# A change to a kernel

A Trainium2 kernel in raw Bass. Each change is traced through the code before it is run; then its result is given, and at the end why.

## The inputs

From the reference program:

~~~python
D_MODEL = 1024
BATCH = 1
SEQ = 512
DEPTH = 2
N_HEADS = 16
N_KV_HEADS = 2
HEAD_DIM = 64
GROUP = N_HEADS // N_KV_HEADS
ROT_DIM = HEAD_DIM // 4
ROPE_THETA = 500000.0
WINDOW = 128
BLOCK = 128
CONV_CH = D_MODEL // 2
CONV_WIDTH = 31
D_FF = -(-(8 * D_MODEL) // (3 * 256)) * 256
EPS = 1e-6
Q_W = N_HEADS * HEAD_DIM
KV_W = N_KV_HEADS * HEAD_DIM
IN_W = Q_W + 2 * KV_W + 2 * CONV_CH + 2 * D_MODEL
SPLITS = tuple(int(s) for s in np.cumsum([Q_W, KV_W, KV_W, CONV_CH, CONV_CH, D_MODEL])[:])
DEPTH_2 = 1
CHUNK = 128
RET_HEADS = 4
RET_DK = 128
RET_DV = 256
RET_QK_W = RET_HEADS * RET_DK
RET_V_W = RET_HEADS * RET_DV
SGU_GROUPS = 4
SGU_W = 1024
SGU_GW = SGU_W // SGU_GROUPS
D_FF_2 = 2816
CONV_W = 3
ROPE_BASE = 10000.0
IN_SPLITS = (RET_QK_W, RET_QK_W, RET_V_W, RET_V_W, SGU_W, SGU_W, D_MODEL, D_MODEL)
IN_W_2 = sum(IN_SPLITS)
_drawn_inputs = setup_inputs
def setup_inputs(seed=0):
    out = dict(first_inputs(seed))
    for name, value in second_inputs(seed + 1).items():
        if name != "x":
            out[name + "_2"] = value
    return out
def setup_inputs(seed=0):
    import zlib
    import numpy as np
    out = dict(_drawn_inputs(seed))
    spreads = {}
    factors = {'norm_mix': 3.009,
     'q_norm': 8.0,
     'k_norm': 8.0,
     'sinks': 18.089,
     'conv_ln_g': 3.41,
     'conv_ln_b': 3.681,
     'sgu_ln_b_2': 20.338,
     'b_spatial_2': 19.359,
     'conv_b_2': 4.06,
     'sgu_ln_g_2': 5.611,
     'g_post_mix_2': 3.79,
     'g_pre_ffn_2': 3.029,
     'g_post_ffn_2': 4.334}
    for name, (base, spread) in spreads.items():
        noise = np.random.default_rng([zlib.crc32(name.encode()), seed]).standard_normal(out[name].shape)
        drawn = base * np.exp(spread * noise) if base else spread * noise
        out[name] = __import__('jax').numpy.asarray(drawn.astype(out[name].dtype))
    for name, factor in factors.items():
        out[name] = (out[name] * factor).astype(out[name].dtype)
    return out
~~~

## The kernel

This version passes the check below. Parts that the changes do not touch are left out, as marked.

~~~python
from contextlib import ExitStack, contextmanager
import itertools
import concourse.bass as bass
from concourse import mybir
import numpy as np
ALU = mybir.AluOpType
ACT = mybir.ActivationFunctionType
F32 = mybir.dt.float32
F32R = mybir.dt.float32r
P = 128
D = 1024
T = 512
KT = D // P
TB = T // P
# ... lines 15 to 18 left out
CT = CONV_CH // P
PADW = T + 32
FF = 2816
FT = FF // P
EPS = 1e-6
# ... lines 24 to 27 left out
CH = 2048
# ... lines 29 to 40 left out
S_SV, S_U, S_SGU, S_RET, S_AR, S_RO, S_OUT, S_UP, S_DOWN = 4, 4, 8, 12, 4, 4, 4, 22, 11
# ... lines 42 to 46 left out
PLAIN = tuple(range(KEPT, FT)) + tuple(range(2 * BLOCK, KEPT))
DOWN_STEPS = ((False, 0), (False, 1), (True, 0), (True, 1), (False, 2), (True, 2), (False, 3), (True, 3))
RING, N_SPOTS = 8, 7
DOWN_CHUNKS = tuple(n for blocks, _ in DOWN_STEPS for n in ((7,) if blocks else (4, 3)))
DOWN_ENDS = tuple(itertools.accumulate(DOWN_CHUNKS))
# ... lines 52 to 57 stand in the diff
C_N = 384
A_QN, A_KN, A_SINK, A_CW, A_CB, A_LG, A_LB, A_GF, A_GN = 0, 1, 2, 18, 142, 146, 150, 154, 162
A_N = 170
B_G0, B_GP, B_GF, B_GO, B_DL, B_CV = 0, 8, 16, 24, 32, 40
B_N = B_CV + 8 * FT
# ... lines 63 to 68 left out
        if sem.name not in self.counts:
# ... lines 70 to 90 left out
        self.eng, self.sem, self.base, self.n = eng, sem, 0, 0
    def up(self, by=1):
        self.n += by
        return by
    def skip(self, by=1):
        self.n += by
    def next(self, by=1):
        self.n += by
        return self.base + self.n
    def now(self, back=0):
        return self.base + (self.n - back)
def program(nc, W, X, CONST, PARL, PARS, ROPE1, ROPE2, SGT, DIST, GOUT, OUT, strides):
    with ExitStack() as ctx:
        def sb(name, shape, dt=F32):
            return ctx.enter_context(nc.sbuf_tensor(name, shape, dt))
        def phase(*tensors):
            made = []
            with ExitStack() as inner:
                for name, shape, dt in tensors:
                    made.append(inner.enter_context(nc.sbuf_tensor(name, shape, dt)))
            return made
# ... lines 112 to 117 stand in the diff
        sumh = sb("sum_hi", [P, T], F32R)
        parl = sb("parl", [P, A_N])
        pars = sb("pars", [P, B_N])
        rstd = sb("rstd", [P, T])
        ssr, sqr = phase(("sum_lo", [P, T], F32R), ("square_lo", [P, 2, T], F32R))
        ssum = sb("ssum", [P, T])
        sq = sb("sq", [P, 2, T])
        tA = sb("tA", [P, T + 2])
        tB = sb("tB", [P, T + 2])
        tC = sb("tC", [P, T])
        tD = sb("tD", [P, T])
        mx = sb("row_max", [P, 8])
# ... lines 130 to 133 left out
        rt = sb("rstd_col", [P, TB])
        mv = sb("mean_var", [P, TB, 2])
        sm = sb("small", [P, 6, 8])
# ... lines 137 to 142 stand in the diff
        xl = sb("in_lo", [P, KT, T], F32R)
        _, _, w3 = phase(("act_hi__", [P, FT, T], F32), ("act__", [P, FT - 2, T], F32), ("w_third_sum", [P, 2, CH // 4], F32))
        acth, actl = phase(("act_hi", [P, FT, T], F32R), ("act_lo", [P, FT, T], F32R))
        _, actf = phase(("act_hi_", [P, FT, T], F32R), ("act", [P, FT, T], F32))
        early = [P, 3, KT // 2, T // 2]
        erh, erl = phase(("early_hi", early, F32R), ("early_lo", early, F32R))
        _, erf = phase(("early_hi_", early, F32R), ("early", early, F32))
        (ga, y, apad, qr, _, kd, _, va, _, pr, pt, _, rope1) = phase(
# ... lines 151 to 167 left out
        _, _, _, yh, yl = phase(
            ("u_gelu_", [P, KT, T], F32), ("sv_hi_", [P, TB, D], F32), ("sv_lo_", [P, TB, D], F32),
            ("y_hi", [P, KT, T], F32R), ("y_lo", [P, KT, T], F32R))
        (msgu, og, dtab, rope2, rqh, rql, rkh, rkl, rvh, rvl, rph, rpl, rqs, rks, rqx) = phase(
# ... lines 172 to 175 left out
            ("q_turned", [P, T], F32), ("k_turned", [P, T], F32), ("q_swapped", [P, T], F32))
        _, _, dist = phase(("msgu_d", [P, KT, T], F32), ("og_d", [P, KT // 2, T], F32), ("dist", [P, 2, DWIN], F32))
# ... lines 178 to 183 stand in the diff
        mm = [psum("mm0", [P, T]), psum("mm1", [P, T])]
        sp = [psum("sp0", [P, 4, 256]), psum("sp1", [P, 4, 256])]
# ... lines 186 to 188 left out
        def sem(name):
            return ctx.enter_context(nc.semaphore(name))
# ... lines 191 to 200 left out
        s_raw = [sem("raw_loaded0"), sem("raw_loaded1")]
        s_front = [sem("front_half_loaded0"), sem("front_half_loaded1")]
        s_whi = sem("w_hi_ready")
        s_w = sem("w_ready")
        s_mm = sem("tile_ready")
        s_half = sem("half_done")
# ... lines 207 to 210 left out
        s_val = sem("vector_value")
# ... lines 212 to 217 left out
        s_sqv = sem("square_for_vector")
# ... lines 219 to 245 left out
        s_do = sem("vector_own")
# ... lines 247 to 254 left out
        s_gout = sem("output_scale_loaded")
        s_xt = sem("x_row_bank_ready")
# ... lines 257 to 266 left out
        s_a3 = [sem("third_sum_by_dma0"), sem("third_sum_by_dma1")]
        s_sm = sem("strassen_product_ready")
# ... lines 269 to 274 stand in the diff
            return og[:, 2 * hd + b // 2, b % 2 * DV:b % 2 * DV + DV]
        kv_rows = [slice(kv * HD, (kv + 1) * HD) for kv in range(2)]
        TH = T // 2
        gout = sq[:, :, :].rearrange("p a t -> p (a t)")
        up_banks = [(mm[0][:], mm[1][:]), (spf[0][:, 0:T], spf[0][:, T:2 * T])]
        four = (*up_banks[0], *up_banks[1])
# ... lines 281 to 286 stand in the diff
        ems, kt, kr, ks = (ga[:, k, :] for k in range(4, KT))
        LEAD = TAPS - 1
        def tile(t, m, lo=0, hi=T):
            if isinstance(m, int):
                return t[:, m, lo:hi]
            return t[:, bass.ds(m, 1), lo:hi].rearrange("p a t -> p (a t)")
        def col(t, c):
            return t[:, c:c + 1] if isinstance(c, int) else t[:, bass.ds(c, 1)]
        def r32(ap):
            return ap.bitcast(F32)
        HK = KT // 2
# ... lines 298 to 343 left out
        def _(e):
            L = Loops(e, "sp", strides)
            w_free, raw_q, k_in, k_turned = (L.count(s) for s in (s_w, s_qr, s_kr, s_kt))
# ... lines 347 to 357 left out
            def load(n, slot, cols=CH):
                e.wait_ge(s_w, w_free.next())
                e.dma_start(raw[:, slot, 0:cols],
                            W[bass.ds(n, 1), :, 0:cols].rearrange("a p c -> (a p) c")).then_inc(s_raw[slot], 16)
            def stage(n0, pairs, cols=(CH, CH)):
                with L.loop(0, pairs) as i:
                    for c in range(2):
                        load(n0 + i * 2 + c, c, cols[c])
# ... lines 366 to 388 left out
            with L.loop(0, DEPTH) as l:
# ... lines 390 to 418 left out
                def pair_weights(n_pair, slot, free, free_third):
                    e.wait_ge(s_so, free)
                    for cs, told in ((slice(2 * OP, CH), s_front[slot]), (slice(0, 2 * OP), s_raw[slot])):
                        e.dma_start(raw[:, slot, cs],
                                    W[bass.ds(n_pair, 1), :, cs].rearrange("a p c -> (a p) c")).then_inc(told, 16)
                    e.wait_ge(s_so, free_third)
                    e.dma_start(w3[:, slot, :], W[bass.ds(n_pair, 1), :, A21].rearrange("a p c -> (a p) c")).then_inc(s_w3[slot], 16)
                for slot in range(2):
                    e.dma_start(w3[:, slot, :],
                                W[bass.ds(n + (gate_up + slot), 1), :, A21].rearrange("a p c -> (a p) c")).then_inc(s_w3[slot], 16)
# ... lines 429 to 459 left out
            load(n + 2, 0)
            load(n + 3, 1)
            for hd in range(RH):
                for i, (to, src, told) in enumerate(((rqx, tA, s_sw), (ssum, tB, s_sk))):
                    e.wait_ge(s_mmf, DEPTH * L_MM + 8 + 8 + 8 + 16 + 2 + 4 * hd + i + 1)
                    swap_halves(to[:], src[:, 0:T], told)
                for c in range(4 + 3 * hd, 7 + 3 * hd):
# ... lines 467 to 480 stand in the diff
        @block.gpsimd
        def _(e):
# ... lines 483 to 485 left out
            guess, scale = L.count(s_qx), L.count(s_qn)
            begun = [L.count(s_w3[0]), L.count(s_w3[1])]
            raws = [L.count(s_raw[0]), L.count(s_raw[1])]
# ... lines 489 to 491 left out
            def sums_by_dma(l, p):
                a, n = p % 2, l * L_CHUNKS + GATE_UP + p
                raws[a].skip(16)
                if p < 2:
                    e.wait_ge(s_raw[a], raws[a].now())
                else:
                    e.wait_ge(s_front[a], fronts[a].next(16))
                e.dma_start(raw[:, a, A21], W[n:n + 1, :, A22].rearrange("a p c -> (a p) c"),
                            accum_op=ALU.add).then_inc(s_a1[a], 16)
                e.wait_ge(s_w3[a], begun[a].next(16))
                e.dma_start(w3[:, a, :], W[n:n + 1, :, A11].rearrange("a p c -> (a p) c"),
                            accum_op=ALU.add).then_inc(s_a3[a], 16)
            def add_squares():
                e.wait_ge(s_zs, zeroed.next())
                for k in range(KT - 1):
# ... lines 507 to 509 left out
                    e.tensor_tensor(ssum[:], ssum[:], sq[:, k % 2, :], ALU.add).then_inc(s_sum, added.up())
                sq_in.skip(1)
                added.skip(1)
            def q_scale():
# ... lines 514 to 522 left out
                e.tensor_tensor(r, r, t, ALU.mult).then_inc(s_qn, scale.up())
# ... lines 524 to 532 left out
            for l in range(0, DEPTH):
# ... lines 534 to 538 left out
                for r in raws:
# ... lines 540 to 542 left out
                for p in range(FT):
                    sums_by_dma(l, p)
# ... lines 545 to 550 stand in the diff
            whi_out, tiles, half, taken = L.count(s_whi), L.count(s_mm), L.count(s_half), L.count(s_mmf)
            raws = [L.count(s_raw[0]), L.count(s_raw[1])]
# ... lines 553 to 557 left out
            high, sums = L.count(s_sh), L.count(s_ds)
# ... lines 559 to 563 left out
            probs, sqv = L.count(s_p), L.count(s_sqv)
# ... lines 565 to 567 left out
            def prep(slot, cols=CH, after_half=False):
                e.wait_ge(s_raw[slot], raws[slot].next(16))
                if after_half:
                    e.wait_ge(s_half, half.next())
                else:
                    e.wait_ge(s_mm, tiles.now())
                e.activation(whi[:, slot, 0:cols], raw[:, slot, 0:cols], ACT.Copy).then_inc(s_whi, whi_out.up())
            def prep_out(c):
                e.wait_ge(s_raw[c % 2], raws[c % 2].next(16))
                e.wait_ge(s_mm, tiles.now())
                e.activation(wo[:, c, 0, :], raw[:, c % 2, :], ACT.Copy).then_inc(s_whi, whi_out.up())
            def prep_part(slot, cs):
                e.activation(whi[:, slot, cs], raw[:, slot, cs], ACT.Copy).then_inc(s_whi, whi_out.up())
            def inverse_root(src, dst, signal=None):
                e.activation(src, src, ACT.Ln).then_inc(s_ao, own.up())
                e.wait_ge(s_ao, own.now())
                told = signal or fn
                e.activation(dst, src, ACT.Exp, scale=-0.5).then_inc(told.sem, told.up())
            def hi(dst, src, scale=1.0):
                e.activation(dst, src, ACT.Copy, scale=scale).then_inc(s_fn, fn.up())
            def square(src, k):
                e.activation(tile(sq, k), src, ACT.Square).then_inc(s_sq, sq_out.up())
# ... lines 590 to 592 left out
            def head_root():
                e.wait_ge(s_msf, misc_taken.next())
                e.activation(ks, kt, ACT.Ln).then_inc(s_ao, own.up())
# ... lines 596 to 604 left out
            def exps(s, h):
# ... lines 606 to 609 left out
                for n in range(TB):
# ... lines 611 to 613 left out
                    last = e.activation(p, p, ACT.Exp, bias=ng[:, j:j + 1], accum_out=ls[:, j:j + 1])
                last.then_inc(s_e, ex.up())
            def normalise(h):
                e.wait_ge(s_rl, dens.next())
                for n in range(TB):
                    p = pr[:, h, n, (P if n == 0 else 0):256]
                    last = e.activation(p, p, ACT.Copy, scale=rl[:, 4 * h + n:4 * h + n + 1])
# ... lines 621 to 1064 left out
            def v_take(hd, b):
                e.wait_ge(s_mm, tiles.next())
                e.activation(values(hd, b), mm[b % 2][:, 0:DV], ACT.Copy, scale=rt[:, b:b + 1],
                             accum_out=mv[:, b, 0:1]).then_inc(s_vt, v_out.up())
# ... lines 1069 to 1149 left out
            def square_half(src, m, hs):
                e.activation(sq[:, m % 2, hs], src[:, m, hs], ACT.Square).then_inc(s_sqv, sqv.up())
# ... lines 1152 to 1154 left out
            def new_x(m, hs, dst):
                e.wait_ge(s_val, val.next())
                hi(xh[:, m, hs], x[:, m, hs], pars[:, B_GF + m:B_GF + m + 1])
                e.activation(dst, x[:, m, hs], ACT.Square).then_inc(s_sqv, sqv.up())
# ... lines 1159 to 1182 left out
            hi(sumh[:], ssum[:])
# ... lines 1184 to 1186 left out
            inverse_root(tD[:], rstd[:])
# ... lines 1188 to 1190 left out
            def gelu():
                taken.skip(2)
# ... lines 1193 to 1204 stand in the diff
                    e.activation(xr[:, b, d * T:d * T + T], bank, ACT.Copy).then_inc(s_xe, 1)
            for i in range(0, S_UP // 2 - 1):
# ... lines 1207 to 1211 left out
            act_high(FT - 2)
            for b in range(1, TB):
                x_rows(b)
# ... lines 1215 to 1233 stand in the diff
            whi_in, w_out, tiles, taken = L.count(s_whi), L.count(s_w), L.count(s_mm), L.count(s_mmf)
            misc, misc_taken, fn, val = L.count(s_ms), L.count(s_msf), L.count(s_fn), L.count(s_val)
# ... lines 1236 to 1239 left out
            raw_q, sums, means, scale, dens = (L.count(s) for s in (s_qr, s_hs, s_hm, s_qn, s_rl))
            o_in, o_taken, gate, gel, par = (L.count(s) for s in (s_o, s_of, s_ga, s_gel, s_par))
            fin, sqv, swaps, k_swaps, k_out = (L.count(s) for s in (s_fin, s_sqv, s_sw, s_sk, s_kr))
# ... lines 1243 to 1260 left out
            TT, TS, STT = e.tensor_tensor, e.tensor_scalar, e.scalar_tensor_tensor
# ... lines 1262 to 1264 left out
            def prep(slot, cols=CH, first=0):
                e.wait_ge(s_whi, whi_in.next())
                TT(wlo[:, slot, first:cols], raw[:, slot, first:cols], r32(whi[:, slot, first:cols]),
                   ALU.subtract).then_inc(s_w, w_out.up())
            def prep_out(c):
                e.wait_ge(s_whi, whi_in.next())
                TT(wo[:, c, 1, :], raw[:, c % 2, :], r32(wo[:, c, 0, :]), ALU.subtract).then_inc(s_w, w_out.up())
            def take(dst, bank, op_in=None):
                e.wait_ge(s_mm, tiles.next())
                TT(dst, four[bank], rstd[:] if op_in is None else op_in, ALU.mult).then_inc(s_mmf, taken.up())
            def mean_square(n, dst):
                e.wait_ge(s_ms, misc.next())
                TS(dst, mi[:], 1.0 / n, EPS, ALU.mult, ALU.add).then_inc(s_msf, misc_taken.up())
# ... lines 1278 to 1282 left out
            def lo(dst, src, hi_, out=None):
                e.wait_ge(s_fn, fn.next())
                told = out or sub
                TT(dst, src, r32(hi_), ALU.subtract).then_inc(told.sem, told.up())
# ... lines 1287 to 1357 left out
            for l in range(0, DEPTH):
                input_norm(ems, zero=False)
                at, tapped = [0], [0] * CT
# ... lines 1361 to 2064 left out
            TT(ssr[:, first], ssum[:, first], r32(sumh[:, first]), ALU.subtract).then_inc(s_rot, rot.up())
# ... lines 2066 to 2085 left out
            e.wait_ge(s_sqv, sqv.next(KT))
            for n in (KT // 2, KT // 4):
                step(TT(z[:, 0:n, second], z[:, 0:n, second], z[:, n:2 * n, second], ALU.add))
            TT(ssum[:, second], z[:, 0, second], z[:, 1, second], ALU.add).then_inc(s_val, val.up())
# ... lines 2090 to 2093 left out
            lo(ssr[:], ssum[:], sumh[:], rot)
            mean_square(D, tD[:])
# ... lines 2096 to 2098 left out
            def take_up(src, bank):
                e.wait_ge(s_mm, tiles.next())
                TT(src[:, 1:T + 1], bank, rstd[:], ALU.mult).then_inc(s_mmf, taken.up())
            def three_taps(b, src, dst):
                e.wait_ge(s_mmf, taken.now())
# ... lines 2104 to 2121 stand in the diff
                    gated_conv(i * 2 + c, b0 + (B_CV + 8 * c), c)
            gated_conv(FT - 2, B_CV + 8 * (FT - 2), 0)
            take_up(tA, up_banks[1][0])
# ... lines 2125 to 2148 stand in the diff
            w_in, tiles, half, taken = L.count(s_w), L.count(s_mm), L.count(s_half), L.count(s_mmf)
            misc, misc_taken, inp, sub, rot = (L.count(s) for s in (s_ms, s_msf, s_in, s_sub, s_rot))
# ... lines 2151 to 2161 left out
            def mm3(out, ah, al, bh, bl, first, last, **kw):
                if out.shape[-1] == 256:
                    out, bh, bl = (t[:, ::-1] for t in (out, bh, bl))
                MM(out, ah, bh, start=first, stop=False, **kw)
                MM(out, ah, bl, start=False, stop=False, **kw)
                return MM(out, al, bh, start=False, stop=last, **kw)
            def product(bank, slot, at, hi_, lo_, ks, ready=None, first=True, last=True):
                for j, k in enumerate(ks):
                    if ready is not None:
                        e.wait_ge(ready.sem, ready.next())
# ... lines 2172 to 2175 left out
            def out_tile(bank, slot, at, hi_, lo_, n_k, ready=None):
                e.wait_ge(s_mmf, taken.next())
                product(bank, slot, at, hi_, lo_, range(n_k), ready).then_inc(s_mm, tiles.up())
# ... lines 2179 to 2221 left out
            def pair(hi_, lo_, ready=None, norm=False):
# ... lines 2223 to 2229 left out
            def plain_part(p, n):
                bank = down_bank(p)
# ... lines 2232 to 2344 left out
            def gated_pair(p):
                a = p % 2
                last = p == FT - 1
# ... lines 2348 to 2369 left out
            def attend(s):
# ... lines 2371 to 2377 left out
                for n in range(TB):
                    w0 = P if n == 0 else 0
                    qt = slice(n * P, (n + 1) * P)
                    kb = slice(max(n - 1, 0) * P, (n + 1) * P)
# ... lines 2382 to 2482 left out
            def token_major(slot, bank, b, ready=None, free=taken):
                e.wait_ge(free.sem, free.next())
                ts = slice(b * P, (b + 1) * P)
                for k in range(KT):
                    if ready is not None:
                        e.wait_ge(ready.sem, ready.next())
                    ws = slice(256 * k, 256 * k + 256)
# ... lines 2490 to 2492 left out
            def wide(slot, b, ready=None, parts=False):
                ts = slice(b * P, (b + 1) * P)
                for j in range(KT // 2):
# ... lines 2496 to 2500 left out
                    ws = slice(T * j, T * j + T)
# ... lines 2502 to 2547 left out
            def retain(hd):
# ... lines 2549 to 2561 left out
                for mb in range(TB):
                    cs = slice(mb * P, (mb + 1) * P)
# ... lines 2564 to 2570 left out
                for d, dst in ((0, ob[:]), (1, spf[0][:, 0:T])):
                    for mb in range(TB):
                        cs = slice(d * P, (d + 1) * P)
# ... lines 2574 to 2632 left out
            e.wait_ge(s_w, w_in.next())
# ... lines 2634 to 2643 left out
            e.wait_ge(s_w, w_in.next())
# ... lines 2645 to 2654 left out
            for j, ks in ((2, range(KT - 3, KT)), (3, range(KT))):
                up_half(j, second, ks).then_inc(s_mm, tiles.up())
            with L.loop(1, S_UP // 2):
                for c, pair_of in enumerate(up_banks):
                    e.wait_ge(s_w, w_in.next())
                    for d, bank in enumerate(pair_of):
                        e.wait_ge(s_mmf, taken.next())
                        half_product(bank, whi[:, c, :], wlo[:, c, :], CH // 2 * d,
                                     slice(0, T)).then_inc(s_mm, tiles.up())
            def turn_x(b):
                left, right = rows[b]
# ... lines 2666 to 2669 left out
                for m in range(KT):
                    bank = (left, right)[m // TB]
# ... lines 2672 to 2712 stand in the diff
    i = np.arange(P)
    j = np.arange(256)
# ... lines 2715 to 2717 left out
def rope_tables(theta, rot, width):
    half = rot // 2
# ... lines 2720 to 2738 left out
def kernel(**inputs):
# ... lines 2740 to 2742 left out
    W = np.zeros((N_CHUNKS, P, CH), np.float32)
    at = [0]
# ... lines 2745 to 2752 left out
        W[at[0]] = m[:, c0:c0 + 256].reshape(KT, P, 256).transpose(1, 0, 2).reshape(P, CH)
# ... lines 2754 to 2800 left out
        all_tiles(a["w_out"][l], OUT_ORDER)
# ... lines 2802 to 2815 left out
    q0, k0, v0, g0, us0, sv0, ar0, as0 = (int(o) for o in offs)
# ... lines 2817 to 2820 left out
    all_tiles(w[:, as0:as0 + D])
    all_tiles(a["w_sgu_o_2"])
    for h in range(RH):
        tiles_chunk((w, q0 + h * DK), (w, k0 + h * DK))
        columns_chunk(w, v0 + h * DV)
        tiles_chunk((w, g0 + h * DV), (w, g0 + h * DV + P))
    all_tiles(w[:, ar0:ar0 + D])
# ... lines 2828 to 2836 stand in the diff
    pars[:, B_GO:B_GO + KT] = by_tile(a["g_post_ffn_2"])
    pars[:, B_G0:B_G0 + KT] = by_tile(a["norm_mix"][0])
    pars[:, B_DL:B_DL + 2 * RH] = np.broadcast_to(a["ret_decay_logit_2"].reshape(-1), (P, 2 * RH))
    cv = np.concatenate([a["conv_w_2"], a["conv_b_2"][None]], 0)
    pars[:, B_CV:] = cv.reshape(4, 2, FT, P).transpose(3, 2, 1, 0).reshape(P, 8 * FT)
    sgt = np.zeros((P, 2 * D + 2 * SGU_G * P), np.float32)
    sgt[:, 0:D] = np.broadcast_to(a["sgu_ln_g_2"], (P, D))
    sgt[:, D:2 * D] = np.broadcast_to(a["sgu_ln_b_2"], (P, D))
    sgt[:, 2 * D:2 * D + SGU_G * P] = np.broadcast_to(a["b_spatial_2"].reshape(-1), (P, SGU_G * P))
    sgt[:, 2 * D + SGU_G * P:] = a["w_spatial_2"].transpose(2, 0, 1).reshape(P, SGU_G * P)
# ... lines 2847 to 2852 left out
    for _ in range(2):
        nc = bacc.Bacc("TRN2", target_bir_lowering=False, num_devices=1)
        args = [nc.dram_tensor(f"in_{n}_dram", v.shape, F32, kind="ExternalInput").ap() for n, v in arrays.items()]
        args.append(nc.dram_tensor("out_0_dram", (P, TB, D), F32, kind="ExternalOutput").ap())
# ... lines 2857 to 2860 left out
~~~

## The check

Each version is built for the chip and then run in the instruction-level simulator with its race detector on. The run must end, and the outputs must be finite and agree with the reference within bounds. A version can fail by a data race, a semaphore race, a deadlock, NaN or inf, wrong values, a read of memory that it has not written, or a refusal by the build. The simulator fills memory that was never written with NaN and refuses most reads of bytes that still belong to an earlier tile.

## Change 1, to the kernel above

~~~diff
--- before.py
+++ after.py
@@ -52,6 +52,10 @@
 D_SPOTS = DOWN_ENDS[-1]
 BLOCK_AT = (0, 3, 3, 3, 1, 2, 0)
 UP_FREES = (0, 1, 3, 4, 5, 6, 2, 7)
+ROW_K, ROW_BLOCK = 6, 8
+ROW_USES = 20
+ROW_A11, ROW_S1, ROW_A12, ROW_S2, ROW_S4, ROW_S3, ROW_A22, ROW_AGAIN = 3, 5, 7, 9, 11, 13, 15, 17
+ROW_ORDER = (2, 3, 0, 1)
 S_CHUNKS = S_SV + S_U + S_SGU + S_RET + S_AR + S_RO + S_OUT + S_UP + S_DOWN
 N_CHUNKS = DEPTH * L_CHUNKS + S_CHUNKS
 C_ID, C_MASK = 0, 128
@@ -112,6 +116,8 @@
         raw = sb("w_raw", [P, 2, CH])
         whi = sb("w_hi", [P, 2, CH], F32R)
         wlo = sb("w_lo", [P, 2, CH], F32R)
+        op2h, op2l = phase(("row_operand2_hi", [P, ROW_BLOCK, T // 2], F32R),
+                           ("row_operand2_lo", [P, ROW_BLOCK, T // 2], F32R))
         x = sb("x", [P, KT, T])
         cst = sb("cst", [P, C_N])
         onr = sb("ones", [P, 2, P], F32R)
@@ -137,6 +143,8 @@
         lg = sb("log_gamma", [P, 8])
         qs = sb("q_scale", [P, 3, 8])
         sb("to_512_bytes", [P, 92])
+        op0h, op0l = phase(("row_operand0_hi", [P, ROW_BLOCK, T // 2], F32R),
+                           ("row_operand0_lo", [P, ROW_BLOCK, T // 2], F32R))
         zr, xr = phase(("z_rows", [P, TB, D], F32), ("x_rows", [P, TB, D], F32))
         xh = sb("in_hi", [P, KT, T], F32R)
         (xf,) = phase(("in_sum", [P, KT, T], F32))
@@ -178,6 +186,10 @@
         _, _, ogh, ogl, ar = phase(
             ("msgu_", [P, KT, T], F32), ("og_", [P, KT, T], F32), ("og_hi", [P, KT, T], F32R),
             ("og_lo", [P, KT, T], F32R), ("sig_ar", [P, KT, T], F32))
+        a6h, a6l, af, chain, op1h, op1l = phase(
+            ("act_first_hi", [P, ROW_K, T], F32R), ("act_first_lo", [P, ROW_K, T], F32R),
+            ("act_rest", [P, 2 * ROW_BLOCK, T], F32), ("w_chain", [P, 2, CH], F32),
+            ("row_operand1_hi", [P, ROW_BLOCK, T // 2], F32R), ("row_operand1_lo", [P, ROW_BLOCK, T // 2], F32R))
         z, wo = phase(("z", [P, KT, T], F32), ("w_out", [P, S_OUT, 2, CH], F32R))
         def psum(name, shape):
             return ctx.enter_context(nc.psum_tensor(name, shape, F32))
@@ -269,6 +281,17 @@
         s_sc = sem("product_copied")
         s_sv = sem("product_taken")
         s_cv = sem("kept_act_ready")
+        s_cr = [sem("chain_loaded0"), sem("chain_loaded1")]
+        s_c3 = [sem("third_begun0"), sem("third_begun1")]
+        s_ca = [sem("sum_by_dma0"), sem("sum_by_dma1")]
+        s_ws = sem("chain_sum_ready")
+        s_dm = sem("row_part_done")
+        s_dc = sem("row_product_copied")
+        s_dt = sem("row_product_taken")
+        s_ts = sem("row_token_sum")
+        s_th = sem("row_operand_high")
+        s_tok = sem("row_operand_ready")
+        s_dr = sem("row_half_ready")
         rstd_c = sq[:, 1, :]
         swapped1 = sq[:, 1, :]
         def values(hd, b):
@@ -281,6 +304,15 @@
         wide_banks = (0, 2, 3, 1)
         rows = [(spf[1][:, 0:T], spf[1][:, T:2 * T]), (ob[:], mi[:]), *up_banks]
         halves = (slice(0, TH), slice(TH, T))
+        bank_11, bank_21, bank_12, bank_22 = ([rows[b][d] for b in bs] for bs, d in
+                                              (((0, 1), 0), ((0, 1), 1), ((2, 3), 0), ((2, 3), 1)))
+        q11, q12, q21, q22 = (af[:, k:k + ROW_BLOCK, h] for k in (0, ROW_BLOCK) for h in halves)
+        t1_sum = x[:, KT // 2:, :].rearrange("p a (b c) -> p (a b) c", b=2)
+        row_copy_1, row_copy_2, row_copy_5 = [tA[:, 0:T], tB[:, 0:T]], [tC[:], tD[:]], [ssum[:], rstd[:]]
+        def row_use(u):
+            return 4 * u + 4 if u < ROW_A11 else 12 + 2 * (u - 2) if u < ROW_AGAIN else 44
+        def row_part(u, i):
+            return row_use(u) - 1 + i
         ident = cst[:, C_ID:C_ID + P]
         ones = onr[:, 0, :].bitcast(F32)
         two = onr[:, 1, 0:P:HD].bitcast(F32)
@@ -467,14 +499,37 @@
                     load(n + c, c % 2)
             stage(n + (4 + 3 * RH), (S_RET + S_AR + S_RO + S_OUT + S_UP - 4 - 3 * RH) // 2)
             n += S_RET + S_AR + S_RO + S_OUT + S_UP
+            c11, c21, c22, c12 = (n + ROW_K // 2 + 2 * i for i in range(4))
+            def row_load(dst, c, landed):
+                e.dma_start(dst, W[c:c + 1].rearrange("a p c -> (a p) c")).then_inc(landed, 16)
+            for h in range(2):
+                row_load(chain[:, h, :], c21 + h, s_cr[h])
             load(n, 0)
             e.wait_ge(s_free, 1)
             e.dma_start(gout, GOUT[:]).then_inc(s_gout, 16)
             load(n + 1, 1)
-            stage(n + 2, S_DOWN // 2 - 1)
-            load(n + S_DOWN - 1, 0)
+            made = lambda u: w_free.now() + 1 + u
+            e.wait_ge(s_w, made(0))
+            row_load(raw[:, 0, :], n + 2, s_raw[0])
+            for h in range(2):
+                e.wait_ge(s_w, made(1 + h))
+                row_load(raw[:, 1 - h, :], c11 + h, s_raw[1 - h])
+            for h in range(2):
+                e.wait_ge(s_ws, 1 + h)
+                row_load(raw[:, 1 - h, :], c12 + h, s_raw[1 - h])
+            for h in range(2):
+                e.wait_ge(s_ws, 3 + h)
+                row_load(raw[:, 1 - h, :], c21 + h, s_c3[h])
+            for h in range(2):
+                e.wait_ge(s_w, made(ROW_S4 + h))
+                row_load(chain[:, h, :], c22 + h, s_cr[h])
+            for h in range(2):
+                e.wait_ge(s_w, made(ROW_S3 + h))
+                row_load(raw[:, 1 - h, :], n + h, s_raw[1 - h])
+            e.wait_ge(s_w, made(ROW_A22))
+            row_load(chain[:, 0, :], n + 2, s_cr[0])
             for j in range(2 * TB):
-                b, cs = j // 2, slice(j % 2 * T, j % 2 * T + T)
+                b, cs = ROW_ORDER[j // 2], slice(j % 2 * T, j % 2 * T + T)
                 e.wait_ge(s_fin, j + 1)
                 e.dma_start(OUT[:, b, cs], zr[:, b, cs]).then_inc(s_out, 16)
             e.wait_ge(s_out, 16 * 2 * TB)
@@ -545,6 +600,14 @@
                 for r in raws:
                     r.skip(16 * (L_DOWN // 2))
                 add_squares()
+            c11 = N_CHUNKS - S_DOWN + ROW_K // 2
+            c22 = c11 + 4
+            for dst, c, begun in (([chain[:, h, :] for h in range(2)], c22, s_cr),
+                                  ([raw[:, 1 - h, :] for h in range(2)], c11, s_c3)):
+                for h in range(2):
+                    e.wait_ge(begun[h], 16)
+                    e.dma_start(dst[h], W[c + h:c + h + 1].rearrange("a p c -> (a p) c"),
+                                accum_op=ALU.add).then_inc(s_ca[h], 16)
         @block.scalar
         def _(e):
             L = Loops(e, "act", strides)
@@ -1193,12 +1256,20 @@
                 e.wait_ge(s_val, val.next())
                 e.activation(tC[:], tC[:], ACT.Gelu_apprx_tanh).then_inc(s_fn, fn.up())
             def act_high(m):
-                e.wait_ge(s_val, val.next())
-                hi(tile(acth, m), tD[:])
+                if m < ROW_K:
+                    e.wait_ge(s_val, val.next())
+                    hi(a6h[:, m, :], tD[:])
+                else:
+                    val.skip(1)
+            def operand_high(dst, src, scale=1.0):
+                e.activation(dst, src, ACT.Copy, scale=scale).then_inc(s_th, 1)
             def gated_conv(m, c):
                 gelu()
                 next_weights(c)
                 act_high(m)
+                if m in (16, 17):
+                    ks = slice((m - 16) * HK, (m - 16) * HK + HK)
+                    operand_high(op1h[:, ks, :], q11[:, ks, :], -1.0)
             def x_rows(b):
                 for d, bank in enumerate(rows[b]):
                     e.wait_ge(s_xt, 2 * b + d + 1)
@@ -1215,19 +1286,78 @@
             gelu()
             act_high(FT - 1)
             e.preload_act_table_set(LN_EXP)
-            for c in range(2, S_DOWN):
-                prep(c % 2, after_half=True)
-            for b, pair in enumerate(rows):
-                for d, bank in enumerate(pair):
-                    e.wait_ge(s_mm, tiles.next())
-                    e.activation((tC, tD)[d][:], bank, ACT.Square, scale=float(D) ** -0.5,
-                                 accum_out=mx[:, 2 * b + d:2 * b + d + 1]).then_inc(s_sqv, sqv.up())
+            def row_high(u, src):
+                e.wait_ge(s_dm, row_use(u - 2))
+                e.activation(whi[:, u % 2, :], src, ACT.Copy).then_inc(s_whi, whi_out.up())
+            def row_high_loaded(u):
+                e.wait_ge(s_raw[u % 2], raws[u % 2].next(16))
+                row_high(u, raw[:, u % 2, :])
+            def row_copies(u, src, dst):
+                for i in range(2):
+                    e.wait_ge(s_dm, row_part(u + 1, i))
+                    e.activation(dst[i], src[i], ACT.Copy).then_inc(s_dc, 1)
+            def row_square(src, b, d, junk):
+                e.wait_ge(s_sqv, sqv.now(1))
+                e.activation(row_copy_1[junk], src, ACT.Square, scale=float(D) ** -0.5,
+                             accum_out=mx[:, 2 * b + d:2 * b + d + 1]).then_inc(s_sqv, sqv.up())
+            def row_root(b, d):
                 e.wait_ge(s_val, val.next())
                 e.wait_ge(s_sqv, sqv.now())
-                e.activation(sm[:, b, 0:1], mx[:, 2 * b + 1:2 * b + 2], ACT.Ln,
+                e.activation(sm[:, b, 0:1], mx[:, 2 * b + d:2 * b + d + 1], ACT.Ln,
                              bias=rt[:, b:b + 1]).then_inc(s_ao, own.up())
                 e.wait_ge(s_ao, own.now())
                 e.activation(rt[:, b:b + 1], sm[:, b, 0:1], ACT.Exp, scale=-0.5).then_inc(s_fn, fn.up())
+            row_high_loaded(2)
+            e.wait_ge(s_ts, 1)
+            operand_high(op2h[:], t1_sum)
+            operand_high(op0h[:], q21)
+            row_high_loaded(ROW_A11)
+            row_high_loaded(ROW_A11 + 1)
+            e.wait_ge(s_ca[0], 16)
+            row_high(ROW_S1, chain[:, 0, :])
+            row_copies(ROW_A11, bank_21, row_copy_1)
+            e.wait_ge(s_ca[1], 16)
+            row_high(ROW_S1 + 1, chain[:, 1, :])
+            e.wait_ge(s_ts, 2)
+            operand_high(op1h[:], q11)
+            row_high_loaded(ROW_A12)
+            row_copies(ROW_S1, bank_12, row_copy_5)
+            row_high_loaded(ROW_A12 + 1)
+            operand_high(op2h[:], q22)
+            for u, n in ((ROW_S2, 1), (ROW_S4, 3)):
+                for h in range(2):
+                    e.wait_ge(s_ws, n + h)
+                    row_high(u + h, chain[:, h, :])
+                    if u == ROW_S4 and h == 0:
+                        row_copies(ROW_S2, bank_21, row_copy_2)
+                        e.wait_ge(s_ts, 3)
+                        operand_high(op1h[:], q12)
+            for b in range(2):
+                e.wait_ge(s_dr, 1 + b)
+                row_square(zr[:, b, 0:T], b, 0, b)
+            for h in range(2):
+                e.wait_ge(s_ca[h], 32)
+                row_high(ROW_S3 + h, raw[:, 1 - h, :])
+            e.wait_ge(s_ts, 4)
+            operand_high(op2h[:], q21)
+            for h in range(2):
+                e.wait_ge(s_cr[h], 32)
+                row_high(ROW_A22 + h, chain[:, h, :])
+            row_high_loaded(ROW_AGAIN)
+            for i in range(2):
+                e.wait_ge(s_dr, 3 + i)
+                row_square(zr[:, 2 + i, T:], 2 + i, 1, i)
+            row_high_loaded(ROW_AGAIN + 1)
+            e.wait_ge(s_cr[0], 48)
+            row_high(ROW_AGAIN + 2, chain[:, 0, :])
+            for i in range(2):
+                e.wait_ge(s_dr, 5 + i)
+                row_square(zr[:, 2 + i, 0:T], 2 + i, 0, i)
+                row_root(2 + i, 0)
+            for i in range(2):
+                e.wait_ge(s_dm, 47 + i)
+                row_square(bank_21[i], i, 1, i)
+                row_root(i, 1)
         @block.vector
         def _(e):
             L = Loops(e, "dve", strides)
@@ -2104,18 +2234,24 @@
                 step(TS(dst[:], src[:, 0:T], col(pars, b), col(pars, b + 3), ALU.mult, ALU.add))
                 step(STT(dst[:], src[:, 1:T + 1], col(pars, b + 1), dst[:], ALU.mult, ALU.add))
                 return STT(dst[:], src[:, 2:T + 2], col(pars, b + 2), dst[:], ALU.mult, ALU.add)
-            def gated_product():
+            def gated_product(m):
                 e.wait_ge(s_do, own.now())
                 e.wait_ge(s_fn, fn.next())
-                TT(tD[:], tC[:], tD[:], ALU.mult).then_inc(s_val, val.up())
+                TT(tD[:] if m < ROW_K else af[:, m - ROW_K, :], tC[:], tD[:], ALU.mult).then_inc(s_val, val.up())
             def gated_conv(m, b0, c):
                 take_up(tA, up_banks[c][0])
                 three_taps(b0, tA, tC).then_inc(s_val, val.up())
                 take_up(tB, up_banks[c][1])
                 three_taps(b0 + 4, tB, tD).then_inc(s_do, own.up())
-                gated_product()
+                gated_product(m)
                 prep(1 - c)
-                lo(tile(actl, m), tD[:], tile(acth, m))
+                if m < ROW_K:
+                    lo(a6l[:, m, :], tD[:], a6h[:, m, :])
+                if m in (17, 18):
+                    ks = slice((m - 17) * HK, (m - 17) * HK + HK)
+                    e.wait_ge(s_th, m - 16)
+                    STT(op1l[:, ks, :], q11[:, ks, :], -1.0, r32(op1h[:, ks, :]), ALU.mult,
+                        ALU.subtract).then_inc(s_tok, 1)
             for i in range(0, S_UP // 2 - 1):
                 b0 = e.snap(i * 16)
                 for c in range(2):
@@ -2125,24 +2261,90 @@
             take_up(tB, up_banks[1][1])
             three_taps(B_CV + 8 * (FT - 1), tA, tC).then_inc(s_val, val.up())
             three_taps(B_CV + 8 * (FT - 1) + 4, tB, tD).then_inc(s_do, own.up())
-            gated_product()
-            lo(tile(actl, FT - 1), tD[:], tile(acth, FT - 1))
-            for c in range(2, S_DOWN):
-                prep(c % 2)
-            e.wait_ge(s_gout, 16)
-            for b, pair in enumerate(rows):
-                for d, bank in enumerate(pair):
-                    cs = slice(d * T, d * T + T)
-                    e.wait_ge(s_sqv, sqv.next())
-                    if d == 0:
-                        TS(rt[:, b:b + 1], mx[:, 2 * b:2 * b + 1], EPS, None, ALU.add).then_inc(s_val, val.up())
-                    TT(zr[:, b, cs], bank, gout[:, cs], ALU.mult).then_inc(s_do, own.up())
+            gated_product(FT - 1)
+            def row_low(u, src):
+                e.wait_ge(s_whi, whi_in.next())
+                TT(wlo[:, u % 2, :], src, r32(whi[:, u % 2, :]), ALU.subtract).then_inc(s_w, w_out.up())
+            def row_low_raw(u):
+                row_low(u, raw[:, u % 2, :])
+            def operand_low(n, dst, src, high):
+                e.wait_ge(s_th, n)
+                TT(dst[:], src, r32(high[:]), ALU.subtract).then_inc(s_tok, 1)
+            def token_sum(dst, a, b, op):
+                TT(dst, a, b, op).then_inc(s_ts, 1)
+            def chain_sum(h):
+                TT(chain[:, h, :], chain[:, h, :], raw[:, 1 - h, :], ALU.add).then_inc(s_ws, 1)
+            def early_half(b, d):
+                TS(rt[:, b:b + 1], mx[:, 2 * b + d:2 * b + d + 1], EPS, None, ALU.add).then_inc(s_val, val.up())
+                cs = slice(d * T, d * T + T)
+                TT(zr[:, b, cs], zr[:, b, cs], gout[:, cs], ALU.mult).then_inc(s_do, own.up())
+            def output_row(b):
                 e.wait_ge(s_fn, fn.next())
                 e.wait_ge(s_do, own.now())
                 for d in range(2):
                     cs = slice(d * T, d * T + T)
                     STT(zr[:, b, cs], zr[:, b, cs], rt[:, b:b + 1], xr[:, b, cs],
                         ALU.mult, ALU.add).then_inc(s_fin, fin.up())
+            row_low_raw(2)
+            e.wait_ge(s_xt, 2 * TB)
+            e.wait_ge(s_val, val.now())
+            token_sum(t1_sum, q11, q12, ALU.subtract)
+            e.wait_ge(s_ts, 1)
+            token_sum(q11, t1_sum, q22, ALU.add)
+            token_sum(q12, q12, q22, ALU.subtract)
+            row_low_raw(ROW_A11)
+            operand_low(3, op2l, t1_sum, op2h)
+            operand_low(4, op0l, q21, op0h)
+            row_low_raw(ROW_A11 + 1)
+            e.wait_ge(s_ts, 2)
+            token_sum(q21, q21, q11, ALU.subtract)
+            for h in range(2):
+                row_low(ROW_S1 + h, chain[:, h, :])
+                chain_sum(h)
+            operand_low(5, op1l, q11, op1h)
+            row_low_raw(ROW_A12)
+            row_low_raw(ROW_A12 + 1)
+            operand_low(6, op2l, q22, op2h)
+            for h in range(2):
+                row_low(ROW_S2 + h, chain[:, h, :])
+                chain_sum(h)
+            for b in range(2):
+                e.wait_ge(s_dm, row_use(ROW_A12 + 1))
+                e.wait_ge(s_dc, 1 + b)
+                TT(zr[:, b, 0:T], bank_11[b], row_copy_1[b], ALU.subtract).then_inc(s_dr, 1)
+            row_low(ROW_S4, chain[:, 0, :])
+            row_low(ROW_S4 + 1, chain[:, 1, :])
+            operand_low(7, op1l, q12, op1h)
+            for h in range(2):
+                row_low(ROW_S3 + h, raw[:, 1 - h, :])
+            operand_low(8, op2l, q21, op2h)
+            row_low(ROW_A22, chain[:, 0, :])
+            for i in range(2):
+                e.wait_ge(s_dm, row_part(ROW_S3 + 1, i))
+                TT(zr[:, 2 + i, T:], bank_21[i], row_copy_5[i], ALU.subtract).then_inc(s_dt, 1)
+            row_low(ROW_A22 + 1, chain[:, 1, :])
+            for i in range(2):
+                e.wait_ge(s_dt, 1 + i)
+                TT(zr[:, 2 + i, T:], zr[:, 2 + i, T:], bank_22[i], ALU.add).then_inc(s_dr, 1)
+            row_low_raw(ROW_AGAIN)
+            row_low_raw(ROW_AGAIN + 1)
+            row_low(ROW_AGAIN + 2, chain[:, 0, :])
+            e.wait_ge(s_gout, 16)
+            e.wait_ge(s_sqv, sqv.next(4))
+            for b, d in ((2, 1), (3, 1), (0, 0), (1, 0)):
+                early_half(b, d)
+            for i in range(2):
+                e.wait_ge(s_dm, 45 + i)
+                z0 = zr[:, 2 + i, 0:T]
+                TT(z0, bank_12[i], row_copy_2[i], ALU.subtract).then_inc(s_dr, 1)
+                e.wait_ge(s_sqv, sqv.next())
+                TT(z0, z0, gout[:, 0:T], ALU.mult).then_inc(s_do, own.up())
+                output_row(2 + i)
+            for i in range(2):
+                e.wait_ge(s_dm, 47 + i)
+                e.wait_ge(s_sqv, sqv.next())
+                TT(zr[:, i, T:], bank_21[i], gout[:, T:], ALU.mult).then_inc(s_do, own.up())
+                output_row(i)
         @block.tensor
         def _(e):
             L = Loops(e, "pe", strides)
@@ -2672,41 +2874,66 @@
                     ins = e.transpose(bank[:, m % TB * P:m % TB * P + P], x[:, m, b * P:(b + 1) * P], ident)
                     if m % TB == TB - 1:
                         ins.then_inc(s_xt, 1)
-            def rows_product(c, b, d):
+            def part_done(ins):
+                ins.then_inc(s_dm, 1)
+            def plain_rows(u, b, d, first=False, last=False):
+                p = u % ROW_AGAIN
                 for j in range(2):
-                    k = 2 * c + j
+                    k = 2 * p + j
                     ws = slice(j * D + d * T, j * D + d * T + T)
                     ts = slice(b * P, (b + 1) * P)
-                    if b == d == 0:
+                    if u < ROW_A11 and b == d == 0:
                         e.wait_ge(s_sub, sub.next())
-                    if k == 0:
+                    if first and j == 0:
                         e.wait_ge(s_xe, 2 * b + d + 1)
-                    ins = mm3(rows[b][d], acth[:, k, ts], actl[:, k, ts], whi[:, c % 2, ws], wlo[:, c % 2, ws],
-                              k == 0, k == FT - 1)
+                    ins = mm3(rows[b][d], a6h[:, k, ts], a6l[:, k, ts], whi[:, u % 2, ws], wlo[:, u % 2, ws],
+                              first and j == 0, last and j == 1, skip_group_check=True)
                 return ins
+            def block_rows(u, banks, hi_, lo_, first, ready=None):
+                for h in range(2):
+                    e.wait_ge(s_w, w_in.next())
+                    for i in range(2):
+                        if ready is not None and h == 0:
+                            e.wait_ge(ready[0], ready[1] + i)
+                        for j in range(HK):
+                            k, ts = h * HK + j, slice(i * P, i * P + P)
+                            ws = slice(j * T, j * T + T)
+                            ins = mm3(banks[i], hi_[:, k, ts], lo_[:, k, ts], whi[:, (u + h) % 2, ws],
+                                      wlo[:, (u + h) % 2, ws], first and h == j == 0, h == 1 and j == HK - 1,
+                                      skip_group_check=True)
+                        part_done(ins)
             for b in range(TB - 1):
                 turn_x(b)
-            last = S_DOWN - 1
-            for c in range(last - 1):
+            for u in range(ROW_A11):
                 e.wait_ge(s_w, w_in.next())
-                for b in range(TB):
-                    if c == 0 and b == TB - 2:
+                for b, d in ((0, 0), (1, 0), (2, 1), (3, 1)):
+                    if u == 0 and b == 2:
                         turn_x(TB - 1)
-                    for d in range(2):
-                        ins = rows_product(c, b, d)
-                ins.then_inc(s_half, half.up())
+                    part_done(plain_rows(u, b, d, u == 0, u == ROW_A11 - 1))
+            e.wait_ge(s_tok, 2)
+            block_rows(ROW_A11, bank_21, op1h, op1l, True)
+            e.wait_ge(s_tok, 3)
+            block_rows(ROW_S1, bank_12, op2h, op2l, True)
+            e.wait_ge(s_tok, 4)
+            block_rows(ROW_A12, bank_11, op0h, op0l, False)
+            e.wait_ge(s_tok, 5)
+            block_rows(ROW_S2, bank_21, op1h, op1l, False, (s_dc, 1))
+            e.wait_ge(s_tok, 6)
+            block_rows(ROW_S4, bank_12, op2h, op2l, False, (s_dc, 3))
+            e.wait_ge(s_tok, 7)
+            block_rows(ROW_S3, bank_21, op1h, op1l, False, (s_dc, 5))
+            e.wait_ge(s_tok, 8)
+            block_rows(ROW_A22, bank_21, op2h, op2l, False, (s_dt, 1))
+            late = ((2, 0), (3, 0), (0, 1), (1, 1))
             e.wait_ge(s_w, w_in.next())
-            for b in range(2):
-                for d in range(2):
-                    rows_product(last - 1, b, d)
+            for b, d in late:
+                part_done(plain_rows(ROW_AGAIN, b, d))
             e.wait_ge(s_w, w_in.next())
-            for b in range(2):
-                for d in range(2):
-                    rows_product(last, b, d).then_inc(s_mm, tiles.up())
-            for b in range(2, TB):
-                for d in range(2):
-                    rows_product(last - 1, b, d)
-                    rows_product(last, b, d).then_inc(s_mm, tiles.up())
+            for n, (b, d) in enumerate(late):
+                plain_rows(ROW_AGAIN + 1, b, d)
+                if n == 0:
+                    e.wait_ge(s_w, w_in.next())
+                part_done(plain_rows(ROW_AGAIN + 2, b, d, last=True))
 def constants():
     c = np.zeros((P, C_N), np.float32)
     c[:, C_ID:C_ID + P] = np.eye(P)
@@ -2828,9 +3055,16 @@
     all_tiles(a["w_ret_o_2"])
     all_tiles(a["w_out_2"])
     up_chunks(a["w_up_2"])
-    for c in range(S_DOWN):
-        W[at[0]] = a["w_down_2"][2 * c * P:2 * (c + 1) * P].reshape(2, P, D).transpose(1, 0, 2).reshape(P, CH)
+    w = a["w_down_2"]
+    for c in range(ROW_K // 2):
+        W[at[0]] = w[2 * c * P:2 * (c + 1) * P].reshape(2, P, D).transpose(1, 0, 2).reshape(P, CH)
         at[0] += 1
+    for i, kb in ((0, 0), (1, 0), (1, 1), (0, 1)):
+        k0 = (ROW_K + ROW_BLOCK * kb) * P
+        for r0 in (k0, k0 + ROW_BLOCK // 2 * P):
+            r = w[r0:r0 + ROW_BLOCK // 2 * P, i * T:i * T + T]
+            W[at[0]] = r.reshape(ROW_BLOCK // 2, P, T).transpose(1, 0, 2).reshape(P, CH)
+            at[0] += 1
     assert at[0] == N_CHUNKS
     pars[:, B_GP:B_GP + KT] = by_tile(a["g_post_mix_2"])
     pars[:, B_GF:B_GF + KT] = by_tile(a["g_pre_ffn_2"])
~~~

### Trace

1. Hunks in order.
 - Constants: ROW_K=6, block 8, use numbers up to 19.
 - Phases: op2h/op2l over `x`; op0h/op0l over `zr`/`xh`; a6h, a6l, af, chain, op1 over the old acth/actl.
 - Fourteen new semaphores, bank lists, quadrants q11..q22, copy buffers.
 - Sync: chain/raw loads, output order 2,3,0,1.
 - GpSimd: four accumulating DMAs.
 - Scalar: `act_high` limited to m<6, operand highs, row copies, squares, roots.
 - Vector: sums, lows, new finish.
 - Tensor: plain and block products.
 - Host: last 8 down chunks reordered.

2. Bytes per partition. a6h 12288, a6l 12288, af 32768, chain 16384, op1h 8192, op1l 8192 make 90112, equal to acth+actl (2 x 45056). op2h+op2l = 16384 = `x`; op0h+op0l = 16384 = `zr`. No growth.

3. Does the algebra hold? The host writes (i,kb) = 00,10,11,01, so with c11=n+3 the names c21=n+5, c22=n+7, c12=n+9 are (column half, k block), and 3+8=11=S_DOWN. Call the weights A and the activations q.
 - bank_21 gets A11·(-q11).
 - bank_12 gets (A21+A22)(q11-q12).
 - bank_11 gets plain + A12·q21, and subtracting copy_1 gives A11q11+A12q21. Right.
 - S2=S1+A11, S4=S2+A12, S3=A21+A11. This is Winograd's form with the first weight row negated: P1=-A11q11, P5=S1·T1, T1=q12-q11, T2=q22-T1.
 - New q11 = t1_sum+q22 = T2; new q12 = -(q22-q12) = -T3; new q21 = q21-T2 = -T4.
 - bank_21 after S2 is U2=P1+P6. C12 = -P5+S4·q22-U2, right. After S3 it is U3; C22 = U3-(-P5)+plain, right; after A22, C21. The ROW_AGAIN passes add the plain part to bank_12 and bank_21, which lacked it. Correct.

4. Weight order. `made(u) = w_free.now()+1+u`: load(n+1) waited for chunk n-1's low part, so made(0) is use 0. Vector increments s_w for 2; 3,4; 5,6; 7,8; 9,10; 11,12; 13,14; 15,16; 17,18,19, and scalar runs `row_high` in the same order. c11 goes to raw[1] then raw[0], as 3%2=1 and 4%2=0. c12 follows `s_ws` 1,2, raised after `chain_sum` read raw. c21 follows s_ws 3,4 and signals s_c3, so the s_raw counts used by `row_high_loaded` (2,3,4,7,8,17,18) match exactly.

5. Chain and accumulates. GpSimd waits s_cr[h]>=16, adds c22, s_ca=16; scalar waits 16 before S1. Then it waits s_c3[h]>=16, adds c11 into raw[1-h], s_ca=32; scalar waits 32 before S3. Each accumulate waits for its base load's full count, as the Trainium skill's DMA page demands. Chain reload waits made(11+h), after the S4 reader; the third load waits made(15). s_cr values 32 and 48 match.

6. Does the first chain load overwrite live `w_out`? It lies at 57344..73728, inside wo. Sync reaches it after late S_UP loads that waited on s_w, whose vector preps follow `take_up` of up tiles; PE had finished the output product by then. Ordered. a6l[0] at 12288 hits z tile 6, but the normalisation that fed rstd precedes `take_up`.

7. s_dm counts. Plain uses give 4,8,12; uses 3..16 give 14..40; use 17 gives 44; finals 45..48. `row_use(16)=12+28=40` agrees. `row_high(u)` waits row_use(u-2): u=3 waits 8, u=9 waits 22, u=19 waits 44, all PE reads of that slot. wlo is covered through s_whi.

8. Operand rewrites.
 - s_th order: 1,2 (-q11), 3 op2h, 4 op0h, 5 op1h, 6 op2h, 7 op1h, 8 op2h; `operand_low` uses 3..8 and s_tok follows, PE waiting 2..8.
 - op1h number 5 comes after high 6 waited 16, so A11 is done.
 - op2h number 6 comes after copies waited 20, S1 done.
 - op1h number 7 comes after 28, S2 done.
 - op2h number 8 comes after high 14 waited 32, S4 done.
 - First -q11: at m=16 scalar's `gelu` waits a count that includes product 15, so m=6..13 are written.

9. In-place sums. t1_sum is x's upper half, which is op2l. Vector waits `s_xt, 2 * TB`, so all transposes of x finished. t1 is read for q11 before `operand_low(3)` overwrites it element for element. q21 is overwritten only after `operand_low(4)` waited s_th 4, so scalar's op0h read is closed. op0h over xh is after s_ts 1, itself after the last up tile.

10. Skipped signals. For m>=6 `val.skip(1)` leaves scalar's s_val count at two per m; s_fn loses one increment and vector loses one `lo`. s_sub gives 6, PE takes 3x2. The removed s_mm and s_half increments lose their waits too.

11. PSUM. Plain (3,1) waits s_xe 8, so every bank is evacuated before block products start. bank_21 and bank_12 open with start; A12 adds to bank_11 with the bits set. S2 waits s_dc 1+i, S4 3+i, S3 5+i: each copy is read out before PE writes that bank. Vector reads bank_21 after s_dm 35+i and PE's A22 waits s_dt 1+i. bank_22 has no writer by then. Each row view is a full 2 KiB bank, so final reads at 45 meet PE elsewhere. At 47+i scalar squares first and vector waits s_sqv, so there is no double read.

12. Slots of `zr`. C11 writes zr[0:2] (op0h) after s_dm 24, A12 finished; zr[2:4] (op0l) later still. copy_1 as square junk follows s_dr, after vector read it.

13. Norm finish. Vector takes `sqv.next(4)`, the squares (0,0),(1,0),(2,1),(3,1), and `early_half` raises s_val for b=2,3,0,1; `row_root` runs 2,3,0,1 with d=0,0,1,1, each adding the other half through rt. s_dr is 1,2 then 3,4 then 5,6, matching. z0 is re-read only after s_sqv, which followed s_dr. Output rows use the same order as ROW_ORDER with s_fin j+1.

14. Deadlock? Scalar high 2 waits s_dm 4, needing turn_x(3) and s_xe 8; `x_rows` precedes it on scalar, and vector's last `take_up` does not need it. Copies of S2 wait 28, needing row_low 10, which vector runs before its C11 waits. High 17 waits 38, needing s_dt, which vector raises after row_low 15. No cycle appears. The body of `turn_x` is partly left out, but its place at u=0, b=2 is as before.

15. Weighing: no fault found. The riskiest access is op2l overwriting x in place and its later rewrites, closed by `e.wait_ge(s_xt, 2 * TB)` and by scalar's s_dm waits before each high. Remaining risk is in unseen counters and the numerical bound. The forecast is that it passes.

Verdict before the run: it passes the check (chance of passing: 84 in 100).

### Result

The version passed the check. It also gave the right result on a Trainium2 chip.

## Why change 1 passed

A near version failed with a data race:

~~~text
PsumBankConflict: PSUM bank conflict (core 0): DVE READ(sp1) and the earlier Activation READ(sp1) both use PSUM bank 5, partitions 0-31, and nothing orders them: the earlier instruction is Activation instruction #1610 and engine DVE is only synchronized with Activation instructions through #1609.
Prior Instruction I-4474 : ACT Activation wait:S[square_for_vector]>=37 out=[dt.float32@tA_set:[[514, 128], [1, 512]], dt.float32@row_max_set+1:[[8, 128], [1, 1]]] in=[dt.float32@sp1_set+512:[[1024, 128], [1, 512]], 0, 0.03125, 0] func=ActivationFunctionType.Square  update:S[square_for_vector]++1
[cut]
~~~

From that version to this one:

~~~diff
--- before.py
+++ after.py
@@ -2343,5 +2343,5 @@
             for i in range(2):
                 e.wait_ge(s_dm, 47 + i)
-                sqv.skip(1)
+                e.wait_ge(s_sqv, sqv.next())
                 TT(zr[:, i, T:], bank_21[i], gout[:, T:], ALU.mult).then_inc(s_do, own.up())
                 output_row(i)
~~~

The near version broke at the finish of the last two output rows. After `s_dm` reaches `47 + i`, two engines read the same PSUM bank. Scalar runs `row_square(bank_21[i], i, 1, i)`, and Vector runs `TT(zr[:, i, T:], bank_21[i], gout[:, T:], ALU.mult)`. For i = 0 the bank is `rows[0][1]`, that is `spf[1][:, T:2 * T]`, the upper half of `sp1`.

Both waits on `s_dm` order only the matmul before each reader, not the readers against each other. The line that does is `e.wait_ge(s_sqv, sqv.next())`, the count raised by the Activation that squares this bank.

The near version replaced that wait by `sqv.skip(1)`. Its message shows the result: DVE READ(sp1) and the Activation READ(sp1) at `sp1_set+512`, func Square, updating `square_for_vector`, with DVE synchronized only through #1609 when #1610 is the reader. The later wait on `s_fn` in `output_row` comes after the multiply, so it cannot help.

The rule is stated by the message and by the Trainium skill's page "PSUM — Partial Sum Buffer": two engines on one bank and quadrant collide, reads against reads included.

The trace in hindsight. The forecast was right. Step 11 covers the point where the near version broke: "At 47+i scalar squares first and vector waits s_sqv, so there is no double read" names the exact line whose loss makes the near version fail. Recounted and correct: `row_use` values 14, 22, 36, 40 and 44, `s_dm` 45 to 48, `s_th` 1 to 8, `s_cr` 32 and 48, the 90112 bytes. The last step called the in-place `op2l` writes over `x` riskiest, while the near run points to the final read of `bank_21`; that is a ranking, not an error. Steps 6 and 14 lean on left-out lines (the earlier use of `w_out` and the body of `turn_x`). The pass settles their doubts, and the doubt about the numerical bound, for this version and input.

To carry over. When a change lets Scalar and Vector both read a matmul result straight from one PSUM bank, check that one engine waits on the other's completion count. A shared wait on the matmul's semaphore does not separate two readers.
